# A change to a kernel

A Trainium2 kernel in Tile for eight cores. Each change is traced through the code before it is run; then its result is given, and at the end why.

## The inputs

From the reference program:

~~~python
D_MODEL = 2048
BATCH = 1
SEQ = 256
DEPTH = 2
CTX_LEN = 256
GRID_W = 64
MIX_WIDTH = D_MODEL
F_GROUPS = 4
F_WIDTH = MIX_WIDTH // 4
F_GDIM = F_WIDTH // F_GROUPS
POOL_WINDOWS = (2, 4, 8, 16)
P_GROUPS = len(POOL_WINDOWS)
P_WIDTH = MIX_WIDTH // 4
P_GDIM = P_WIDTH // P_GROUPS
RET_WIDTH = MIX_WIDTH // 2
RET_HEADS = 8
RET_DK = RET_WIDTH // RET_HEADS
RET_CHUNK = 128
N_BRANCH = 3
ROPE_BASE = 10000.0
EPS = 1e-6
F_X_OFF = 0
F_G_OFF = F_X_OFF + F_WIDTH
P_X_OFF = F_G_OFF + F_WIDTH
P_G_OFF = P_X_OFF + P_WIDTH
R_Q_OFF = P_G_OFF + P_WIDTH
R_K_OFF = R_Q_OFF + RET_WIDTH
R_V_OFF = R_K_OFF + RET_WIDTH
R_G_OFF = R_V_OFF + RET_WIDTH
MG_OFF = R_G_OFF + RET_WIDTH
IN_WIDTH = MG_OFF + N_BRANCH * D_MODEL
kernel_name = "hybrid_fourier_pool_retention_dit"
_drawn_inputs = setup_float32
def setup_float32(seed: int = 0) -> dict:
    key = jax.random.key(0)
    ks = jax.random.split(key, 20)
    f32 = jnp.float32
    D = D_MODEL
    def nrm(k, shape, scale):
        return jax.random.normal(k, shape, f32) * scale
    base_decay = (5.0 + jnp.arange(RET_HEADS, dtype=f32)) * math.log(2.0)
    return {
        "x": nrm(ks[0], (BATCH, SEQ, D), 1.0),
        "c": nrm(ks[1], (BATCH, D), 1.0),
        "ctx": nrm(ks[2], (BATCH, CTX_LEN, D), 1.0),
        "c_ctx": nrm(ks[3], (D,), 1.0),
        "w_ada": nrm(ks[4], (DEPTH, D, 3 * D), D ** -0.5),
        "b_ada": nrm(ks[5], (DEPTH, 3 * D), 0.01),
        "norm_g": 1.0 + nrm(ks[6], (DEPTH, D), 0.02),
        "w_in": nrm(ks[7], (DEPTH, D, IN_WIDTH), D ** -0.5),
        "w_fourier": nrm(ks[8], (DEPTH, F_GROUPS, F_GDIM, F_GDIM), F_GDIM ** -0.5),
        "w_pool": nrm(ks[9], (DEPTH, P_GROUPS, P_GDIM, P_GDIM), P_GDIM ** -0.5),
        "pool_scale": 1.0 + nrm(ks[10], (DEPTH, P_WIDTH), 0.02),
        "ret_decay_logit": base_decay[None, None, :] + nrm(ks[11], (DEPTH, 2, RET_HEADS), 0.1),
        "w_up_fourier": nrm(ks[12], (DEPTH, F_WIDTH, D), F_WIDTH ** -0.5),
        "w_up_pool": nrm(ks[13], (DEPTH, P_WIDTH, D), P_WIDTH ** -0.5),
        "w_up_ret": nrm(ks[14], (DEPTH, RET_WIDTH, D), RET_WIDTH ** -0.5),
        "w_out": nrm(ks[15], (DEPTH, D, D), D ** -0.5),
        "final_norm_g": 1.0 + nrm(ks[16], (D,), 0.02),
    }
def setup_float32(seed=0):
    import zlib
    import numpy as np
    out = dict(_drawn_inputs(seed))
    spreads = {}
    factors = {'b_ada': 3.219, 'norm_g': 2.99, 'pool_scale': 7.593, 'final_norm_g': 2.909}
    for name, (base, spread) in spreads.items():
        noise = np.random.default_rng([zlib.crc32(name.encode()), seed]).standard_normal(out[name].shape)
        drawn = base * np.exp(spread * noise) if base else spread * noise
        out[name] = __import__('jax').numpy.asarray(drawn.astype(out[name].dtype))
    for name, factor in factors.items():
        out[name] = (out[name] * factor).astype(out[name].dtype)
    return out
def setup_inputs():
    return {k: jnp.asarray(v).astype(jnp.bfloat16) for k, v in setup_float32(0).items()}
~~~

## The kernel

This version passes the check below.

~~~python
import math
import ml_dtypes
import numpy as np
from concourse import mybir
import concourse.bass as bass
ALL = ("core_a", "core_b", "hbm")
BF = mybir.dt.bfloat16
F32 = mybir.dt.float32
ACT = mybir.ActivationFunctionType
OP = mybir.AluOpType
AX = mybir.AxisListType
RG = [list(range(8))]
N = 256
D = 2048
EPS = 1e-6
DK = 128
def input_shard_spec():
    return {
        "w_up_fourier": (None, None, ALL),
        "w_up_pool": (None, None, ALL),
        "w_up_ret": (None, None, ALL),
        "w_out": (None, None, ALL),
        "ret_decay_logit": (None, None, ALL),
    }
def _constants():
    bf = ml_dtypes.bfloat16
    t = np.arange(N)
    c = np.arange(128)
    ang_n = 2 * np.pi * np.outer(t, t) / N
    ang_c = 2 * np.pi * np.outer(c, c) / 128
    a_mat = np.zeros((8, 128, 2, 512), np.float64)
    b_mat = np.zeros((8, 128, 3, 128), np.float64)
    flag = np.zeros((8, 128, 2), np.float32)
    for r in range(8):
        if r < 4:
            a0, a1 = np.cos(ang_n) / 16, -np.sin(ang_n) / 16
            b_mat[r, :, 0] = np.cos(ang_c) / math.sqrt(128)
            b_mat[r, :, 1] = np.sin(ang_c) / math.sqrt(128)
            flag[r, :, 0] = 1.0
        else:
            w = (2, 4, 8, 16)[r - 4]
            lo, hi = np.clip(t - w // 2, 0, N), np.clip(t + w // 2, 0, N)
            p = ((t[None, :] >= lo[:, None]) & (t[None, :] < hi[:, None])) / (hi - lo)[:, None] - np.eye(N)
            a0, a1 = p.T, np.zeros((N, N))
            b_mat[r, :, 2] = np.eye(128)
            flag[r, :, 1] = 1.0
        a = np.concatenate([a0, a1], axis=1)
        a_mat[r] = a.reshape(2, 128, 512).transpose(1, 0, 2)
    cols = np.stack([N - 1 - c, N - 1 - 128 - c, c, 128 + c], axis=1)
    inv = 10000.0 ** (-np.arange(32) / 32.0)
    pos = np.stack([t // 64, t % 64])
    d = np.arange(128)
    ang = pos[d // 64] * inv[d % 32][:, None]
    rot = np.zeros((128, 128))
    for x in range(128):
        if (x % 64) < 32:
            rot[x, x + 32] = -1
        else:
            rot[x, x - 32] = 1
    cf = np.concatenate([cols, np.cos(ang), np.sin(ang)], axis=1)
    cb = np.concatenate([rot.T, np.eye(128), np.ones((128, 128))], axis=1)
    return dict(
        a=a_mat.reshape(8 * 128, 1024).astype(bf),
        b=b_mat.reshape(8 * 128, 384).astype(bf),
        flag=flag.reshape(8 * 128, 2),
        cf=np.ascontiguousarray(cf, np.float32),
        cb=np.ascontiguousarray(cb).astype(bf),
    )
def kernel(tc, ins, outs):
    with (
        tc.sbuf_pool(name="cst", bufs=1) as cp,
        tc.sbuf_pool(name="wk", bufs=1) as wk,
        tc.sbuf_pool(name="wts", bufs=1) as wp,
        tc.psum_pool(name="ps", bufs=1) as pp,
        tc.manual_schedule(
            engines={mybir.EngineType.PE, mybir.EngineType.SP, mybir.EngineType.DVE, mybir.EngineType.Activation}
        ),
    ):
        _body(tc, ins, outs, cp, wk, wp, pp)
def _body(tc, ins, outs, cp, wk, wp, pp):
    nc = tc.nc
    V, S, PE, SP, G = nc.vector, nc.scalar, nc.tensor, nc.sync, nc.gpsimd
    K = _constants()
    cten = {n: nc.inline_tensor(a, name="cst" + n) for n, a in K.items()}
    i32 = mybir.dt.int32
    x_in, ctx_in = ins["x"], ins["ctx"]
    wv = [ins["w_in"][l].rearrange("(k p) c -> p k c", p=128) for l in range(2)]
    av = [ins["w_ada"][l].rearrange("(k p) c -> p k c", p=128) for l in range(2)]
    def mmt(shape=(128, 512), dt=F32):
        return pp.tile(list(shape), dt, name="mm", tag="mm", bufs=5)
    def aux(shape, dt=F32):
        return pp.tile(list(shape), dt, name="aux", tag="aux", bufs=3)
    def w256(dt=BF, shape=(128, 16, 256), name="w256"):
        return wp.tile(list(shape), dt, name=name, tag="w256", bufs=8)
    def wkt(shape, dt, name, bufs=1):
        return wk.tile(list(shape), dt, name=name, tag=name, bufs=bufs)
    SYNC = mybir.DependencyInfo(mybir.DependencyClass.Sync, mybir.DependencyReason.DATA)
    chain = []
    def ld2(t, src, col, w):
        for h in range(2):
            ks = slice(h * 8, h * 8 + 8)
            ld(t[:, ks], src[:, ks, bass.ds(col, w)])
    def ld(out, in_, depth=2, after=None):
        i = SP.dma_start(out=out, in_=in_)
        if len(chain) >= depth:
            tc.add_manual_dep(i.ins, chain[-depth].ins.name, SYNC, reason="bounded DMA queue")
        if after is not None:
            tc.add_manual_dep(i.ins, after.ins.name, SYNC, reason="the gather goes first")
        chain.append(i)
        return i
    cb = cp.tile([128, 384], BF, name="cb")
    rot, idb, oneb = cb[:, 0:128], cb[:, 128:256], cb[:, 256:384]
    stage = cp.tile([76, 128], BF, name="stage")
    stage2 = cp.tile([4, 128], BF, name="stage2")
    warm_t = cp.tile([128, 3, 2, 256], BF, name="warm_t", tag="tg0", bufs=1)
    warm_in = warm_t[:, 0].rearrange("p a b -> p (a b)")
    V.memset(warm_in, 0.0)
    raw = cp.tile([64, 2048], BF, name="raw", tag="gm10", bufs=1)
    pid = SP.partition_id()
    pid4 = pid % 4
    fpo = pid * 128 + (pid // 4) * 512
    for v, src in enumerate((ctx_in, x_in)):
        ld(raw[v * 32 : v * 32 + 32, :], src[0, bass.ds(pid * 32, 32), :], 3)
    lgt = cp.tile([128, 4], BF, name="lgt")
    S.dma_start(out=lgt[:], in_=ins["ret_decay_logit"].rearrange("l d h -> (l d h)").partition_broadcast(128))
    cc = cp.tile([128, 4], F32, name="cc")
    cf = cp.tile([128, 512], F32, name="cf")
    ccol, cos, sin = cc[:], cf[:, 0:256], cf[:, 256:512]
    S.dma_start(out=stage[0:16, :], in_=ins["c"][0].rearrange("(k p) -> k p", p=128))
    S.dma_start(out=stage[16:32, :], in_=ins["c_ctx"].rearrange("(k p) -> k p", p=128))
    S.dma_start(out=cb[:], in_=cten["cb"][:, :])
    S.dma_start(out=stage[32:64, :], in_=ins["norm_g"].rearrange("l (k p) -> (l k) p", p=128))
    S.dma_start(out=cc[:], in_=cten["cf"][:, 0:4])
    ada = {}
    def load_ada(l, j, depth=2):
        t = ada[l, j] = w256(name="ada")
        for h in range(2):
            ld(t[:, h * 8 : h * 8 + 8], av[l][:, h * 8 : h * 8 + 8, bass.ds(pid * 256 + j * 2048, 256)], depth)
    load_ada(0, 1, 3)
    bav = ins["b_ada"].rearrange("l (j c) -> (l j) c", j=3)
    for k in range(2):
        SP.dma_start(out=stage[64 + k * 6 : 70 + k * 6, :], in_=bav[:, bass.ds(pid * 256 + k * 128, 128)])
    load_ada(0, 0, 3)
    p1w = [None, None]
    def load_p1(l):
        uvk = wp.tile([128, 16, 384], BF, name="uvk", tag="uvk", bufs=1)
        q, rg, fg = (wp.tile([128, 16, 128], BF, name=n, tag="w128", bufs=4) for n in ("wq", "wrg", "wfg"))
        p1w[l] = uvk, q, rg, fg
        order = [
            (uvk[:, :, 256:384], pid * 128 + 3072),
            (q, pid * 128 + 2048),
            (uvk[:, :, 128:256], pid * 128 + 4096),
            (uvk[:, :, 0:128], fpo),
            (rg, pid * 128 + 5120),
            (fg, fpo + 512),
        ]
        if not l:
            order = order[0:2] + order[4:6] + order[2:4]
        for t, c in order:
            for h in range(2):
                ks = slice(h * 8, h * 8 + 8)
                after = yield
                ld(t[:, ks], wv[l][:, ks, bass.ds(c, 128)], 2, after)
    lp = load_p1(0)
    for _ in range(3):
        next(lp)
    gw, upw, outw = {}, {}, {}
    def load_gate(l, b):
        t = gw[l, b] = w256(name="wgate")
        ld2(t, wv[l], pid * 256 + 6144 + b * 2048, 256)
    def load_up(l):
        t = upw[l] = w256(name="wup")
        ld(t[:, 0:4, :], ins["w_up_fourier"][l].rearrange("(k p) c -> p k c", p=128))
        ld(t[:, 4:8, :], ins["w_up_pool"][l].rearrange("(k p) c -> p k c", p=128))
        ld(t[:, 8:16, :], ins["w_up_ret"][l].rearrange("(k p) c -> p k c", p=128))
    def load_out(l):
        t = outw[l] = w256(name="wout")
        src = ins["w_out"][l].rearrange("(k p) c -> p k c", p=128)
        for h in range(2):
            ld(t[:, h * 8 : h * 8 + 8], src[:, h * 8 : h * 8 + 8])
    def rsqrt(out, in_, n):
        n_p, w = out.shape
        xx = wkt([128, w], F32, f"nx{w}", 2)[0:n_p]
        t = wkt([128, w], F32, f"nt{w}", 2)[0:n_p]
        V.tensor_scalar(xx[:], in_, 1.0 / n, EPS, OP.mult, OP.add)
        V.tensor_scalar(out.bitcast(i32), xx[:].bitcast(i32), 1, None, OP.logical_shift_right)
        V.tensor_scalar(out.bitcast(i32), out.bitcast(i32), -1, 0x5F3759DF, OP.mult, OP.add)
        for _ in range(2):
            V.tensor_tensor(t[:], out, out, OP.mult)
            V.scalar_tensor_tensor(t[:], t[:], -0.5, xx[:], OP.mult, OP.mult)
            V.scalar_tensor_tensor(out, t[:], 1.5, out, OP.add, OP.mult)
    def diag_of(cols):
        dg = wkt([128, 2, 128], F32, "dg", 2)
        for tt in range(2):
            V.tensor_scalar(dg[:, tt], idf[:], cols[:, tt : tt + 1], None, OP.mult)
        return dg
    def row_mm(dg):
        rb = aux([128, 256])
        for tt in range(2):
            PE.matmul(rb[:, tt * 128 : (tt + 1) * 128], lhsT=onef[:], rhs=dg[:, tt], start=True, stop=True)
        return rb
    def row_of(cols):
        return row_mm(diag_of(cols))
    def ag(dst, src, stream, pat="R p f -> S p R f"):
        with tc.collective(replica_groups=RG, shared_outs=[dst], sems=1, stream=stream) as cc:
            (recv,) = cc.sems
            inc = cc.remote_dma_broadcast_einops(dst, src, remote_sem=recv, repeat=pat)
            cc.wait_inc(recv, inc, acquire=[dst])
    idf = cp.tile([128, 128], F32, name="idf")
    onef = cp.tile([128, 128], F32, name="onef")
    V.memset(onef[:], 1.0)
    colp = aux([128, 32], BF)
    PE.transpose(colp[:, 0:32], stage[0:32, :], idb[0:32, 0:32])
    sc = cp.tile([128, 2, 16], BF, name="sc")
    dmask, drow, dcol, bmat, psc, xTo = [], [], [], [], [], []
    scr = cp.tile([128, 4, 512], F32, name="scr", tag="gC", bufs=1)
    scd = cp.tile([128, 2, 2, 256], i32, name="scd", tag="gB", bufs=1)
    G.iota(scd[:, 0], [[-128, 2], [1, 256]], base=0, channel_multiplier=-1)
    G.iota(scd[:, 1, 0], [[1, 256]], base=1, channel_multiplier=0)
    G.iota(scd[:, 1, 1], [[-1, 256]], base=256, channel_multiplier=0)
    dif, crow, du, dw = (scr[:, i] for i in range(4))
    G.tensor_copy(dif, scd[:, 0].rearrange("p a b -> p (a b)"))
    G.tensor_scalar(du, dif, 0.0, None, OP.max)
    G.tensor_scalar(dw, dif, 0.0, None, OP.min)
    G.tensor_copy(crow, scd[:, 1].rearrange("p a b -> p (a b)"))
    lx = cp.tile([128, 4], F32, name="lx")
    l1 = cp.tile([128, 4], F32, name="l1")
    lg = cp.tile([128, 4], F32, name="lg")
    nlg = cp.tile([128, 4], F32, name="nlg")
    lsc = cp.tile([128, 1], F32, name="lsc")
    V.memset(lsc[:], -0.5 * math.log(DK))
    V.tensor_scalar(lx[:], lgt[:], -1.0, None, OP.mult)
    V.tensor_tensor(lx[:], lx[:], lgt[:], OP.min)
    V.tensor_scalar(lg[:], lgt[:], 0.0, None, OP.min)
    hT = cp.tile([128, 2, 256, 16], BF, name="hT")
    sqh = cp.tile([64, 2], F32, name="sqh")
    ssq = cp.tile([64, 1], F32, name="ssq")
    rsx = cp.tile([64, 1], F32, name="rsx")
    junk = hT[:].rearrange("p s n k -> p s (n k)")
    V.tensor_tensor_reduce(junk[0:64, 0, 0:1024], raw[:, 0:1024], raw[:, 0:1024], 1.0, 0.0, OP.mult, OP.add, sqh[:, 0:1])
    S.activation(junk[0:64, 1, 0:1024], raw[:, 1024:2048], ACT.Square, accum_out=sqh[:, 1:2])
    S.activation(sc[:].rearrange("p a b -> p (a b)"), colp[:, 0:32], ACT.Silu)
    S.activation(l1[:], lx[:], ACT.Exp)
    S.activation(l1[:], l1[:], ACT.Ln, bias=onef[:, 0:1])
    V.tensor_tensor(ssq[:], sqh[:, 0:1], sqh[:, 1:2], OP.add)
    rsqrt(rsx[:], ssq[:], D)
    V.tensor_scalar(raw[:], raw[:], rsx[:, 0:1], None, OP.mult)
    tp0 = mmt((128, 16, 64), BF)
    mod = [cp.tile([128, 3, 2, 2], F32, name=f"mod{l}") for l in range(2)]
    modp = cp.tile([128, 2, 2, 2], F32, name="modp")
    col = cp.tile([128, 80], F32, name="col")
    def gemv_mm(l, j):
        ps = aux([128, 2, 2])
        for dt in range(2):
            for k in range(16):
                PE.matmul(
                    ps[:, dt, :],
                    lhsT=ada[l, j][:, k, dt * 128 : (dt + 1) * 128],
                    rhs=sc[:, :, k],
                    start=k == 0,
                    stop=k == 15,
                )
        return ps
    def gemv_out(l, j, ps):
        c0 = 64 + l * 3 + j
        for s in range(2):
            dst = mod[l][:, j, :, s] if l or j == 2 else modp[:, :, j, s]
            w = V.tensor_tensor(dst, ps[:, :, 1 - s], col[:, c0 : c0 + 7 : 6], OP.add)
        return w
    def warm(n):
        ps = mmt((128, 512))
        for _ in range(n):
            PE.matmul(ps[:], lhsT=warm_in[:, 0:128], rhs=warm_in, start=True, stop=True)
    ps1 = gemv_mm(0, 1)
    colp2 = aux([128, 76], BF)
    PE.transpose(colp2[:, :], stage[:, :], idb[0:76, 0:76])
    for k in range(16):
        PE.transpose(tp0[:, k, :], raw[:, k * 128 : (k + 1) * 128], idb[0:64, 0:64])
    ps0 = gemv_mm(0, 0)
    warm(16)
    V.tensor_copy(col[:, 0:76], colp2[:])
    gemv_out(0, 1, ps1)
    modw = gemv_out(0, 0, ps0)
    V.tensor_copy(idf[:], idb)
    modg = cp.tile([128, 8, 8], F32, name="modg")
    ag(modg[:], modp[:].rearrange("p t j v -> p (t j v)"), "a")
    lp.send(modw)
    a0 = cp.tile([128, 16, 2], F32, name="a0")
    mg = modg[:].rearrange("p r (t j v) -> p (r t) j v", t=2, j=2)
    g0 = col[:, 32:48].unsqueeze(2).to_broadcast([128, 16, 2])
    V.scalar_tensor_tensor(a0[:], mg[:, :, 1, :], 1.0, g0, OP.add, OP.mult)
    for v in range(2):
        t = wk.tile([128, 16, 32], F32, name="ht", tag="uv", bufs=1)
        pay = wkt([128, 32, 16], BF, f"m{v + 1}", 2 - v)
        V.tensor_tensor(t[:], tp0[:, :, v * 32 : v * 32 + 32], a0[:, :, v].unsqueeze(2).to_broadcast([128, 16, 32]), OP.mult)
        payw = V.tensor_tensor(pay[:].rearrange("p t k -> p k t"), t[:], mg[:, :, 0, v].unsqueeze(2).to_broadcast([128, 16, 32]), OP.add)
        ag(hT[:, v].rearrange("p (r t) k -> p r (t k)", r=8), pay[:].rearrange("p t k -> p (t k)"), "bc"[v])
    V.tensor_tensor(lg[:], lg[:], l1[:], OP.subtract)
    V.tensor_scalar(nlg[:], lg[:], -1.0, None, OP.mult)
    for l in range(2):
        m = cp.tile([128, 512], F32, name=f"dm{l}")
        V.tensor_scalar(m[:], du, lg[:, 2 * l : 2 * l + 1], None, OP.mult)
        V.scalar_tensor_tensor(m[:], dw, nlg[:, 2 * l + 1 : 2 * l + 2], m[:], OP.mult, OP.add)
        S.activation(m[:], m[:], ACT.Exp, bias=lsc[:, 0:1])
        dmask.append(m)
    for l in range(2):
        r = cp.tile([128, 2, 256], F32, name=f"dr{l}")
        w = cp.tile([128, 4], F32, name=f"dc{l}")
        for d in range(2):
            g1_ = lg[:, 2 * l + d : 2 * l + d + 1]
            S.activation(r[:, d], crow[:, d * 256 : d * 256 + 256], ACT.Exp, scale=g1_, bias=lsc[:, 0:1])
            S.activation(w[:, 2 * d : 2 * d + 2], ccol[:, 2 * d : 2 * d + 2], ACT.Exp, scale=g1_)
        drow.append(r)
        dcol.append(w)
    lp.send(payw)
    SP.dma_start(out=cf[:], in_=cten["cf"][:, 4:516])
    SP.dma_start(out=stage2[0:2, :], in_=ins["pool_scale"][:, bass.ds(pid4 * 128, 128)])
    SP.dma_start(out=stage2[2:4, :], in_=ins["norm_g"][1, bass.ds(pid * 256, 256)].rearrange("(k p) -> k p", p=128))
    for _ in lp:
        pass
    cA = cp.tile([128, 2, 512], BF, name="cA")
    cB = cp.tile([128, 3, 128], BF, name="cB")
    flag = cp.tile([128, 2], F32, name="flag")
    SP.dma_start(out=cA[:].rearrange("p a b -> p (a b)"), in_=cten["a"][bass.ds(pid * 128, 128), :])
    SP.dma_start(out=cB[:].rearrange("p a b -> p (a b)"), in_=cten["b"][bass.ds(pid * 128, 128), :])
    SP.dma_start(out=flag[:], in_=cten["flag"][bass.ds(pid * 128, 128), :])
    wfp = cp.tile([128, 2, 2, 128], BF, name="wfp")
    for l in range(2):
        for n, w in enumerate(("w_fourier", "w_pool")):
            SP.dma_start(out=wfp[:, l, n], in_=ins[w][l, bass.ds(pid4, 1)].rearrange("a p c -> p (a c)"))
    for b in range(3):
        load_gate(0, b)
    load_up(0)
    xown = wkt([128, 2, 2, 256], BF, "x1t")
    for s, src in enumerate((ctx_in, x_in)):
        ld(xown[:, s], src[0, :, bass.ds(pid * 256, 256)].rearrange("(t p) c -> p t c", p=128))
    load_ada(0, 2)
    load_ada(1, 1)
    load_ada(1, 2)
    load_out(0)
    load_ada(1, 0)
    lp = load_p1(1)
    for _ in lp:
        pass
    fgrow = cp.tile([128, 256], BF, name="fgrow")
    SP.dma_start(out=fgrow[:], in_=ins["final_norm_g"][bass.ds(pid * 256, 256)].partition_broadcast(128))
    for b in range(3):
        load_gate(1, b)
    load_up(1)
    load_out(1)
    def channel_matrices():
        c3 = aux([128, 4], BF)
        PE.transpose(c3[:, :], stage2[:, :], idb[0:4, 0:4])
        V.tensor_copy(col[:, 76:80], c3[:])
        for l in range(2):
            ps = aux([128, 2, 128])
            PE.matmul(ps[:, 0], lhsT=cB[:, 0], rhs=wfp[:, l, 0], start=True, stop=False)
            PE.matmul(ps[:, 0], lhsT=cB[:, 2], rhs=wfp[:, l, 1], start=False, stop=True)
            PE.matmul(ps[:, 1], lhsT=cB[:, 1], rhs=wfp[:, l, 0], start=True, stop=True)
            b = cp.tile([128, 2, 128], BF, name=f"bm{l}")
            V.tensor_copy(b[:], ps[:])
            bmat.append(b)
            p = cp.tile([128, 1], F32, name=f"psc{l}")
            V.tensor_scalar(p[:], col[:, 76 + l : 77 + l], flag[:, 1:2], flag[:, 0:1], OP.mult, OP.add)
            psc.append(p)
    def own_residual():
        for s in range(2):
            tp = aux([128, 2, 256], BF)
            for dt in range(2):
                for tt in range(2):
                    PE.transpose(
                        tp[:, dt, tt * 128 : (tt + 1) * 128], xown[:, s, tt, dt * 128 : (dt + 1) * 128], idb
                    )
            t = cp.tile([128, 2, 256], BF, name=f"xTo{s}")
            V.tensor_copy(t[:], tp[:])
            xTo.append(t)
    def colmm(w, h, n):
        ps = mmt((128, n))
        for k in range(16):
            PE.matmul(ps[:], lhsT=w(k), rhs=h(k), start=k == 0, stop=k == 15)
        return ps
    def rope_a(ps):
        kb = wkt([128, 256], BF, "ropeb", 2)
        S.activation(kb[:], ps, ACT.Copy)
        t1 = wkt([128, 256], F32, "rope1", 2)
        V.tensor_tensor(t1[:], ps, cos, OP.mult)
        return kb, t1
    def rope_b(kb, t1, name):
        rp = aux([128, 256])
        PE.matmul(rp[:], lhsT=rot, rhs=kb[:], start=True, stop=True)
        t2 = wkt([128, 256], F32, "rope2", 1)
        V.tensor_tensor(t2[:], rp[:], sin, OP.mult)
        o = wkt([128, 256], BF, name, 1)
        V.tensor_tensor(o[:], t1[:], t2[:], OP.add)
        return o
    def state_mm(l, ktok, vtok):
        kd = wkt([128, 2, 2, 128], BF, "kd", 1)
        for jt in range(2):
            for d in range(2):
                V.tensor_scalar(kd[:, d, jt], ktok(jt), dcol[l][:, 2 * d + jt : 2 * d + jt + 1], None, OP.mult)
        def rest():
            sp = aux([128, 2, 128])
            for d in range(2):
                for jt in range(2):
                    PE.matmul(sp[:, d], lhsT=kd[:, d, jt], rhs=vtok(jt), start=jt == 0, stop=jt == 1)
            st = wkt([128, 2, 128], BF, "state", 1)
            S.activation(st[:], sp[:], ACT.Copy)
            return st
        return rest
    def mixers(l, s, kT, qT, uv, srg, sfg, state, gz, streams):
        z = wkt([128, len(gz), 2, 256 // len(gz)], BF, f"z{s}", 1)
        sp = aux([128, 512])
        for jt in range(2):
            PE.matmul(
                sp[:, jt * 256 : (jt + 1) * 256], lhsT=kT[:, jt * 128 : (jt + 1) * 128], rhs=qT[:], start=True, stop=True
            )
        pm = wkt([128, 512], BF, "pm", 1)
        V.tensor_tensor(pm[:], sp[:], dmask[l][:], OP.mult)
        if state is not None:
            qd = wkt([128, 2, 256], BF, "qd", 1)
            for d in range(2):
                V.tensor_tensor(qd[:, d], qT[:], drow[l][:, d], OP.mult)
        ua = aux([128, 512])
        for tt in range(2):
            PE.matmul(ua[:], lhsT=uv[:, tt, 0:128], rhs=cA[:, tt, :], start=tt == 0, stop=tt == 1)
        uab = wkt([128, 512], BF, "uab", 1)
        S.activation(uab[:], ua[:], ACT.Copy)
        yield
        op = aux([128, 256])
        for jt in range(2):
            PE.matmul(
                op[:],
                lhsT=uv[:, jt, 128:256],
                rhs=pm[:, jt * 256 : (jt + 1) * 256],
                start=jt == 0,
                stop=state is None and jt == 1,
            )
        if state is not None:
            for d in range(2):
                PE.matmul(op[:], lhsT=state[:, d], rhs=qd[:, d], start=False, stop=d == 1)
        sq = wkt([128, 256], BF, "sqo", 1)
        S.activation(sq[:], op[:], ACT.Square)
        zf = aux([128, 256])
        for t in range(2):
            PE.matmul(zf[:], lhsT=bmat[l][:, t], rhs=uab[:, t * 256 : (t + 1) * 256], start=t == 0, stop=t == 1)
        yield
        so = aux([128, 2])
        for tt in range(2):
            PE.matmul(so[:, tt : tt + 1], lhsT=sq[:, tt * 128 : (tt + 1) * 128], rhs=oneb[:, 0:1], start=True, stop=True)
        rr = wkt([128, 2], F32, "rrm", 2)
        rsqrt(rr[:], so[:], DK)
        dg = diag_of(rr)
        halves = lambda ap: ap.rearrange("p (h n) -> p h n", h=len(gz))
        V.scalar_tensor_tensor(z[:, :, 0], halves(zf[:]), psc[l][:, 0:1], halves(sfg), OP.mult, OP.mult)
        osr = wkt([128, 256], F32, "osr", 1)
        V.tensor_tensor(osr[:], op[:], srg, OP.mult)
        yield
        rb = row_mm(dg)
        n = 256 // len(gz)
        for i, g in enumerate(gz):
            V.tensor_tensor(z[:, i, 1], rb[:, i * n : i * n + n], osr[:, i * n : i * n + n], OP.mult)
            ag(g[:], z[:, i].rearrange("p a b -> p (a b)"), streams[i])
    def gates(l, h, tg, order):
        for b, dt in order:
            ps = mmt((128, 256))
            for k in range(16):
                PE.matmul(ps[:], lhsT=gw[l, b][:, k, dt * 128 : (dt + 1) * 128], rhs=h(k), start=k == 0, stop=k == 15)
                if k == 7:
                    yield
            S.activation(tg[:, b, dt, :], ps[:], ACT.Tanh, scale=0.5)
            yield
    def run(gen, n=10**6):
        for _ in range(n):
            if next(gen, StopIteration) is StopIteration:
                return
    def up(l, gz, tg, gm, dts, streams):
        for g, dtg in enumerate(dts):
            m = wkt([128, len(dtg), 256], BF, f"m{len(dtg)}", 3 - len(dtg))
            for i, dt in enumerate(dtg):
                ps = mmt((128, 2, 256))
                pr = mmt((128, 256))
                for dst, k0, k1 in ((ps[:, 0], 0, 4), (ps[:, 1], 4, 8), (pr[:], 8, 16)):
                    for k in range(k0, k1):
                        rhs = gz[:, k, 0:256] if k < 8 else gz[:, k - 8, 256:512]
                        PE.matmul(
                            dst, lhsT=upw[l][:, k, dt * 128 : (dt + 1) * 128], rhs=rhs, start=k == k0, stop=k == k1 - 1
                        )
                t0 = wkt([128, 256], BF, "mt0", 2)
                t1 = wkt([128, 256], BF, "mt1", 2)
                t2 = wkt([128, 256], BF, "mt2", 2)
                V.scalar_tensor_tensor(t0[:], tg[:, 0, dt], 1.0, ps[:, 0], OP.add, OP.mult)
                V.scalar_tensor_tensor(t1[:], tg[:, 1, dt], 1.0, ps[:, 1], OP.add, OP.mult)
                V.tensor_tensor(t0[:], t0[:], t1[:], OP.add)
                V.scalar_tensor_tensor(t2[:], tg[:, 2, dt], 1.0, pr[:], OP.add, OP.mult)
                V.tensor_tensor(m[:, i], t0[:], t2[:], OP.add)
            ag(gm[g][:], m[:].rearrange("p a b -> p (a b)"), streams[g])
            yield
    gh = [cp.tile([128, 2, 2], F32, name=f"gh{l}") for l in range(2)]
    a1 = cp.tile([128, 2, 2], F32, name="a1")
    def out0(s, gm, x1, ssg, stream):
        ps = mmt((128, 2, 256))
        sq = wkt([128, 2, 256], BF, "qd", 1)
        for dt in range(2):
            for j, k in enumerate(list(range(0, 16, 2)) + list(range(1, 16, 2))):
                PE.matmul(
                    ps[:, dt],
                    lhsT=outw[0][:, k, dt * 128 : (dt + 1) * 128],
                    rhs=gm(k),
                    start=j == 0,
                    stop=j == 15,
                )
        for dt in range(2):
            V.scalar_tensor_tensor(x1[:, dt], ps[:, dt], gh[0][:, dt, s : s + 1], xTo[s][:, dt], OP.mult, OP.add)
            S.activation(sq[:, dt], x1[:, dt], ACT.Square)
        yield
        pss = aux([128, 2])
        for tt in range(2):
            for dt in range(2):
                PE.matmul(
                    pss[:, tt : tt + 1],
                    lhsT=sq[:, dt, tt * 128 : (tt + 1) * 128],
                    rhs=oneb[:, 0:1],
                    start=dt == 0,
                    stop=dt == 1,
                )
        ssp = wkt([128, 2], F32, f"ssp{s}", 1)
        V.tensor_copy(ssp[:], pss[:])
        ag(ssg[:], ssp[:], stream)
    def norm1(s, ssg, x1, gx, stream):
        rr = wkt([128, 2], F32, "rrn", 2)
        V.tensor_reduce(rr[:], ssg[:].rearrange("p r t -> p t r"), AX.X, OP.add)
        rq = wkt([128, 2], F32, "rrm", 2)
        rsqrt(rq[:], rr[:], D)
        dg = diag_of(rq)
        yield
        rb = row_mm(dg)
        pay = wkt([128, 2, 256], BF, f"pay{s}", 1)
        t = wkt([128, 2, 256], F32, "hn", 1)
        for dt in range(2):
            V.scalar_tensor_tensor(t[:, dt], x1[:, dt], a1[:, dt, s : s + 1], rb[:], OP.mult, OP.mult)
            V.tensor_scalar(pay[:, dt], t[:, dt], mod[1][:, 0, dt, s : s + 1], None, OP.add)
        ag(gx[:], pay[:].rearrange("p a b -> p (a b)"), stream)
    def gbuf(tag, w=512):
        return cp.tile([128, 8, w], BF, name=tag, tag=tag, bufs=1)
    gz = [gbuf("gB"), gbuf("gA")]
    gmx = gbuf("gC")
    gmc = [gbuf(f"gm1{d}", 256) for d in range(2)]
    x1 = [cp.tile([128, 2, 256], F32, name=f"x1{s}") for s in range(2)]
    tg = [cp.tile([128, 3, 2, 256], BF, name=f"tg{s}") for s in range(2)]
    ssg = [cp.tile([128, 8, 2], F32, name=f"ssg{s}") for s in range(2)]
    uvk, wq, wrg, wfg = p1w[0]
    hs = lambda k, v: hT[:, v, :, k]
    hj = lambda k: hT[:, :, :, k].rearrange("p s n -> p (s n)")
    kps = mmt((128, 512))
    for v in range(2):
        for k in range(16):
            PE.matmul(
                kps[:, v * 256 : v * 256 + 256], lhsT=uvk[:, k, 256:384], rhs=hs(k, v), start=k == 0, stop=k == 15
            )
    kTc = wkt([128, 256], BF, "kT0")
    S.activation(kTc[:], kps[:, 0:256], ACT.Copy)
    rk = rope_a(kps[:, 256:512])
    for l in range(2):
        for jt in range(2):
            dg_ = dmask[l][:, jt * 384 : jt * 384 + 128]
            V.scalar_tensor_tensor(dg_, idf[:], DK**-0.5, dg_, OP.mult, OP.add)
    qps = colmm(lambda k: wq[:, k, :], hj, 512)
    qTc = wkt([128, 256], BF, "qT0")
    S.activation(qTc[:], qps[:, 0:256], ACT.Copy)
    rq_ = rope_a(qps[:, 256:512])
    ps = colmm(lambda k: wrg[:, k, :], hj, 512)
    srg = wkt([128, 512], BF, "srg")
    S.activation(srg[:], ps[:], ACT.Silu)
    kTx = rope_b(*rk, "kT1")
    qTx = rope_b(*rq_, "qT1")
    ps = colmm(lambda k: wfg[:, k, :], hj, 512)
    sfg = wkt([128, 512], BF, "sfg")
    S.activation(sfg[:], ps[:], ACT.Silu)
    channel_matrices()
    ktp = aux([128, 2, 128], BF)
    for jt in range(2):
        PE.transpose(ktp[:, jt], kTc[:, jt * 128 : (jt + 1) * 128], idb)
    uv = wkt([128, 4, 256], BF, "uv")
    def uvmm(t, lhs, w, dst, eng):
        ps = mmt((128, 256))
        for k in range(16):
            PE.matmul(ps[:], lhsT=lhs(k), rhs=w(k), start=k == 0, stop=k == 15)
        if eng:
            V.tensor_copy(dst, ps[:])
        else:
            S.activation(dst, ps[:], ACT.Copy)
    for t in range(4):
        uvmm(
            t,
            lambda k: hT[:, t // 2, (t % 2) * 128 : (t % 2) * 128 + 128, k],
            lambda k: uvk[:, k, 0:256],
            uv[:, t],
            t % 2,
        )
        if t == 1:
            st0 = state_mm(0, lambda jt: ktp[:, jt], lambda jt: uv[:, jt, 128:256])
    state = st0()
    mx = mixers(0, 1, kTx, qTx, uv[:, 2:4], srg[:, 256:512], sfg[:, 256:512], state, [gz[1]], "b")
    mc = mixers(0, 0, kTc, qTc, uv[:, 0:2], srg[:, 0:256], sfg[:, 0:256], None, [gz[0]], "c")
    ORD = [(b, dt) for b in range(3) for dt in range(2)]
    gx_f = gates(0, lambda k: hs(k, 1), tg[1], ORD)
    gc_f = gates(0, lambda k: hs(k, 0), tg[0], ORD)
    next(mx)
    run(gx_f, 1)
    next(mx)
    run(gx_f, 1)
    next(mx)
    run(gx_f, 2)
    run(mx)
    next(mc)
    run(gx_f, 1)
    next(mc)
    run(gx_f, 1)
    next(mc)
    run(gx_f, 2)
    run(mc)
    run(gx_f)
    own_residual()
    run(up(0, gz[1], tg[1], [gmx], [(0, 1)], "d"))
    run(gc_f, 2)
    gemv_out(0, 2, gemv_mm(0, 2))
    V.tensor_scalar(gh[0][:], mod[0][:, 2], 0.5, None, OP.mult)
    run(gc_f, 4)
    gemv_out(1, 1, gemv_mm(1, 1))
    gemv_out(1, 2, gemv_mm(1, 2))
    V.tensor_scalar(gh[1][:], mod[1][:, 2], 0.5, None, OP.mult)
    for dt in range(2):
        V.tensor_scalar(a1[:, dt], mod[1][:, 1, dt], 1.0, col[:, 78 + dt : 79 + dt], OP.add, OP.mult)
    ox = out0(1, lambda k: gmx[:, k // 2, (k % 2) * 256 : (k % 2) * 256 + 256], x1[1], ssg[1], "b")
    next(ox)
    run(gc_f, 1)
    run(ox)
    gemv_out(1, 0, gemv_mm(1, 0))
    run(gc_f, 3)
    gxb = gbuf("gA")
    nx = norm1(1, ssg[1], x1[1], gxb, "a")
    next(nx)
    run(gc_f, 1)
    run(nx)
    run(gc_f)
    run(up(0, gz[0], tg[0], gmc, [(0,), (1,)], "cd"))
    uvk, wq, wrg, wfg = p1w[1]
    hx = lambda k: gxb[:, k // 2, (k % 2) * 256 : (k % 2) * 256 + 256]
    kps = colmm(lambda k: uvk[:, k, 256:384], hx, 256)
    rk = rope_a(kps[:])
    qps = colmm(lambda k: wq[:, k, :], hx, 256)
    rq_ = rope_a(qps[:])
    oc = out0(0, lambda k: gmc[k % 2][:, k // 2, :], x1[0], ssg[0], "b")
    next(oc)
    kTx = rope_b(*rk, "kT1")
    uv = wkt([128, 4, 256], BF, "uv")
    for t in range(2):
        uvmm(t, lambda k: hx(k)[:, t * 128 : (t + 1) * 128], lambda k: uvk[:, k, 0:256], uv[:, t], 0)
        if t == 0:
            run(oc)
            qTx = rope_b(*rq_, "qT1")
    ps = colmm(lambda k: wrg[:, k, :], hx, 256)
    srg = wkt([128, 512], BF, "srg")
    S.activation(srg[:, 0:256], ps[:], ACT.Silu)
    ps = colmm(lambda k: wfg[:, k, :], hx, 256)
    sfg = wkt([128, 512], BF, "sfg")
    S.activation(sfg[:, 0:256], ps[:], ACT.Silu)
    ORD1 = [(b, dt) for dt in range(2) for b in range(3)]
    g1 = gates(1, hx, tg[1], ORD1)
    run(g1, 2)
    gcb = gbuf("gB")
    nx = norm1(0, ssg[0], x1[0], gcb, "c")
    next(nx)
    run(g1, 1)
    run(nx)
    run(g1, 3)
    hc = lambda k: gcb[:, k // 2, (k % 2) * 256 : (k % 2) * 256 + 256]
    for t in range(2):
        uvmm(t, lambda k: hc(k)[:, t * 128 : (t + 1) * 128], lambda k: uvk[:, k, 128:384], uv[:, 2 + t], 0)
    st1 = state_mm(1, lambda jt: uv[:, 2 + jt, 128:256], lambda jt: uv[:, 2 + jt, 0:128])
    run(g1, 1)
    state = st1()
    gzb = [gbuf(f"gm1{d}", 256) for d in range(2)]
    mx = mixers(1, 1, kTx, qTx, uv[:, 0:2], srg[:, 0:256], sfg[:, 0:256], state, gzb, "bc")
    next(mx)
    run(g1, 1)
    next(mx)
    run(g1, 1)
    next(mx)
    run(g1, 2)
    run(mx)
    run(g1)
    scn = cp.tile([128, 2, 8, 256], BF, name="gmb", tag="gC", bufs=1)
    gmb = [scn[:, d] for d in range(2)]
    def up1(tt):
        ts = slice(tt * 128, (tt + 1) * 128)
        m = wkt([128, 2, 128], BF, "m1", 2)
        for dt in range(2):
            ps = mmt((128, 3, 128))
            for b, k0, k1 in ((0, 0, 4), (1, 4, 8), (2, 8, 16)):
                for k in range(k0, k1):
                    PE.matmul(
                        ps[:, b],
                        lhsT=upw[1][:, k, dt * 128 : (dt + 1) * 128],
                        rhs=gzb[tt][:, k % 8, (k // 8) * 128 : (k // 8) * 128 + 128],
                        start=k == k0,
                        stop=k == k1 - 1,
                    )
            t3 = wkt([128, 3, 128], BF, "mt3", 2)
            V.scalar_tensor_tensor(t3[:], tg[1][:, :, dt, ts], 1.0, ps[:], OP.add, OP.mult)
            V.tensor_tensor(t3[:, 0], t3[:, 0], t3[:, 1], OP.add)
            V.tensor_tensor(m[:, dt], t3[:, 0], t3[:, 2], OP.add)
        ag(gmb[tt], m[:].rearrange("p a b -> p (a b)"), "da"[tt])
    def out1(tt):
        pso = mmt((128, 256))
        for k in range(16):
            PE.matmul(
                pso[:],
                lhsT=gmb[tt][:, k // 2, (k % 2) * 128 : (k % 2) * 128 + 128],
                rhs=outw[1][:, k, :],
                start=k == 0,
                stop=k == 15,
            )
        x2 = wkt([128, 256], F32, "rope1", 2)
        V.tensor_tensor(x2[:], pso[:], gr[:], OP.mult)
        V.tensor_tensor(x2[:], x2[:], x1t[:, tt], OP.add)
        pay = wkt([128, 258], BF, "payf", 2)
        junk = wkt([128, 256], BF, "sqo", 1)
        S.activation(junk[:], x2[:], ACT.Square, accum_out=pay[:, 256:258].bitcast(F32))
        V.tensor_tensor(pay[:, 0:256], x2[:], fgrow[:], OP.mult)
        gf = wp.tile([128, 8, 258], BF, name="gf", tag="w256", bufs=8)
        ag(gf[:].bitcast(F32), pay[:].bitcast(F32), "bc"[tt])
        return gf
    def store(tt, gf):
        rr = wkt([128, 1], F32, "rrf", 2)
        rq = wkt([128, 1], F32, "rqf", 2)
        V.tensor_reduce(rr[:], gf[:, :, 256:258].bitcast(F32).rearrange("p r t -> p t r"), AX.X, OP.add)
        rsqrt(rq[:], rr[:], D)
        ob = wp.tile([128, 8, 256], BF, name="ob", tag="w128", bufs=4)
        V.tensor_scalar(ob[:, 0:5], gf[:, 0:5, 0:256], rq[:, 0:1], None, OP.mult)
        S.activation(ob[:, 5:8], gf[:, 5:8, 0:256], ACT.Copy, scale=rq[:, 0:1])
        SP.dma_start(out=outs[0][0, tt * 128 : (tt + 1) * 128, :], in_=ob[:].rearrange("p a b -> p (a b)"))
    up1(0)
    up1(1)
    gr = wkt([128, 256], F32, "grow")
    rb = row_of(gh[1][:, :, 1])
    V.tensor_copy(gr[:], rb[:])
    x1t = wk.tile([128, 2, 256], F32, name="x1t", tag="x1t", bufs=1)
    for tt in range(2):
        tp = aux([128, 256])
        for dt in range(2):
            PE.transpose(tp[:, dt * 128 : (dt + 1) * 128], x1[1][:, dt, tt * 128 : (tt + 1) * 128], idf[:])
        V.tensor_copy(x1t[:, tt], tp[:])
    gf0 = out1(0)
    gf1 = out1(1)
    store(0, gf0)
    store(1, gf1)
~~~

## The check

Each version is built for the chip and then run in the instruction-level simulator with its race detector on. The run must end, and the outputs must be finite and agree with the reference within bounds. A version can fail by a data race, a semaphore race, a deadlock, NaN or inf, wrong values, a read of memory that it has not written, or a refusal by the build. The simulator fills memory that was never written with NaN and refuses most reads of bytes that still belong to an earlier tile. Tile gives a tile its slot at its first write; tiles of one tag take their slots in the order in which the code first writes them, while other ready work may be reordered; a deadlock over slots is found when the kernel is built.

## Change 1, to the kernel above

~~~diff
--- before.py
+++ after.py
@@ -57,7 +57,12 @@
             rot[x, x + 32] = -1
         else:
             rot[x, x - 32] = 1
-    cf = np.concatenate([cols, np.cos(ang), np.sin(ang)], axis=1)
+    def comp(f):
+        t = np.zeros((128, 64))
+        t[:64, :4] = f(ang[:64, ::64])
+        t[64:] = f(ang[64:, :64])
+        return t
+    cf = np.concatenate([cols, comp(np.cos), comp(np.sin)], axis=1)
     cb = np.concatenate([rot.T, np.eye(128), np.ones((128, 128))], axis=1)
     return dict(
         a=a_mat.reshape(8 * 128, 1024).astype(bf),
@@ -142,42 +147,97 @@
         SP.dma_start(out=stage[64 + k * 6 : 70 + k * 6, :], in_=bav[:, bass.ds(pid * 256 + k * 128, 128)])
     load_ada(0, 0, 3)
     p1w = [None, None]
+    gw, upw, outw, own = {}, {}, {}, {}
+    def halves_of(name, t, src, depth=2):
+        for h in range(2):
+            ks = slice(h * 8, h * 8 + 8)
+            after = yield f"{name}.{h}"
+            ld(t[:, ks], src(ks), depth, after)
     def load_p1(l):
         uvk = wp.tile([128, 16, 384], BF, name="uvk", tag="uvk", bufs=1)
         q, rg, fg = (wp.tile([128, 16, 128], BF, name=n, tag="w128", bufs=4) for n in ("wq", "wrg", "wfg"))
         p1w[l] = uvk, q, rg, fg
         order = [
-            (uvk[:, :, 256:384], pid * 128 + 3072),
-            (q, pid * 128 + 2048),
-            (uvk[:, :, 128:256], pid * 128 + 4096),
-            (uvk[:, :, 0:128], fpo),
-            (rg, pid * 128 + 5120),
-            (fg, fpo + 512),
+            ("k", uvk[:, :, 256:384], pid * 128 + 3072),
+            ("q", q, pid * 128 + 2048),
+            ("v", uvk[:, :, 128:256], pid * 128 + 4096),
+            ("u", uvk[:, :, 0:128], fpo),
+            ("rg", rg, pid * 128 + 5120),
+            ("fg", fg, fpo + 512),
         ]
         if not l:
             order = order[0:2] + order[4:6] + order[2:4]
-        for t, c in order:
-            for h in range(2):
-                ks = slice(h * 8, h * 8 + 8)
-                after = yield
-                ld(t[:, ks], wv[l][:, ks, bass.ds(c, 128)], 2, after)
-    lp = load_p1(0)
-    for _ in range(3):
-        next(lp)
-    gw, upw, outw = {}, {}, {}
+        for n, t, c in order:
+            yield from halves_of(f"{n}{l}", t, lambda ks: wv[l][:, ks, bass.ds(c, 128)], 2 if l else 3)
+            if n + str(l) == "q0":
+                small_loads_0()
+    def small_loads_0():
+        SP.dma_start(out=cft[:], in_=cten["cf"][:, 4:132])
+        SP.dma_start(out=stage2[0:2, :], in_=ins["pool_scale"][:, bass.ds(pid4 * 128, 128)])
+        SP.dma_start(
+            out=stage2[2:4, :], in_=ins["norm_g"][1, bass.ds(pid * 256, 256)].rearrange("(k p) -> k p", p=128)
+        )
     def load_gate(l, b):
         t = gw[l, b] = w256(name="wgate")
-        ld2(t, wv[l], pid * 256 + 6144 + b * 2048, 256)
+        yield from halves_of(f"g{l}{b}", t, lambda ks: wv[l][:, ks, bass.ds(pid * 256 + 6144 + b * 2048, 256)])
+    def load_ada_late(l, j):
+        t = ada[l, j] = w256(name="ada")
+        yield from halves_of(f"a{l}{j}", t, lambda ks: av[l][:, ks, bass.ds(pid * 256 + j * 2048, 256)])
     def load_up(l):
         t = upw[l] = w256(name="wup")
-        ld(t[:, 0:4, :], ins["w_up_fourier"][l].rearrange("(k p) c -> p k c", p=128))
-        ld(t[:, 4:8, :], ins["w_up_pool"][l].rearrange("(k p) c -> p k c", p=128))
-        ld(t[:, 8:16, :], ins["w_up_ret"][l].rearrange("(k p) c -> p k c", p=128))
+        for n, k0, k1 in (("fourier", 0, 4), ("pool", 4, 8), ("ret", 8, 16)):
+            after = yield f"up{l}.{n}"
+            ld(t[:, k0:k1, :], ins["w_up_" + n][l].rearrange("(k p) c -> p k c", p=128), 2, after)
     def load_out(l):
         t = outw[l] = w256(name="wout")
         src = ins["w_out"][l].rearrange("(k p) c -> p k c", p=128)
-        for h in range(2):
-            ld(t[:, h * 8 : h * 8 + 8], src[:, h * 8 : h * 8 + 8])
+        yield from halves_of(f"out{l}", t, lambda ks: src[:, ks])
+    def bulk():
+        yield from load_p1(0)
+        SP.dma_start(out=cA[:].rearrange("p a b -> p (a b)"), in_=cten["a"][bass.ds(pid * 128, 128), :])
+        SP.dma_start(out=cB[:].rearrange("p a b -> p (a b)"), in_=cten["b"][bass.ds(pid * 128, 128), :])
+        SP.dma_start(out=flag[:], in_=cten["flag"][bass.ds(pid * 128, 128), :])
+        for l in range(2):
+            for n, w in enumerate(("w_fourier", "w_pool")):
+                SP.dma_start(out=wfp[:, l, n], in_=ins[w][l, bass.ds(pid4, 1)].rearrange("a p c -> p (a c)"))
+        for b in range(3):
+            yield from load_gate(0, b)
+        yield from load_up(0)
+        own["x"] = wkt([128, 2, 2, 256], BF, "x1t")
+        for s, src in enumerate((ctx_in, x_in)):
+            after = yield f"own.{s}"
+            ld(own["x"][:, s], src[0, :, bass.ds(pid * 256, 256)].rearrange("(t p) c -> p t c", p=128), 2, after)
+        yield from load_ada_late(0, 2)
+        yield from load_ada_late(1, 1)
+        yield from load_ada_late(1, 2)
+        yield from load_out(0)
+        yield from load_ada_late(1, 0)
+        yield from load_p1(1)
+        SP.dma_start(out=fgrow[:], in_=ins["final_norm_g"][bass.ds(pid * 256, 256)].partition_broadcast(128))
+        for b in range(3):
+            yield from load_gate(1, b)
+        yield from load_up(1)
+        yield from load_out(1)
+    cft = cp.tile([128, 128], F32, name="cft")
+    cA = cp.tile([128, 2, 512], BF, name="cA")
+    cB = cp.tile([128, 3, 128], BF, name="cB")
+    flag = cp.tile([128, 2], F32, name="flag")
+    wfp = cp.tile([128, 2, 2, 128], BF, name="wfp")
+    fgrow = cp.tile([128, 256], BF, name="fgrow")
+    loads = bulk()
+    pending = [next(loads)]
+    def pull(label, after=None):
+        while True:
+            here = pending[0] == label
+            pending[0] = loads.send(after if here else None) if pending[0] != "out1.1" else finish(after if here else None)
+            if here:
+                return
+    def finish(after):
+        try:
+            loads.send(after)
+        except StopIteration:
+            return None
+    pull("k0.0")
     def rsqrt(out, in_, n):
         n_p, w = out.shape
         xx = wkt([128, w], F32, f"nx{w}", 2)[0:n_p]
@@ -284,7 +344,7 @@
     V.tensor_copy(idf[:], idb)
     modg = cp.tile([128, 8, 8], F32, name="modg")
     ag(modg[:], modp[:].rearrange("p t j v -> p (t j v)"), "a")
-    lp.send(modw)
+    pull("k0.1", modw)
     a0 = cp.tile([128, 16, 2], F32, name="a0")
     mg = modg[:].rearrange("p r (t j v) -> p (r t) j v", t=2, j=2)
     g0 = col[:, 32:48].unsqueeze(2).to_broadcast([128, 16, 2])
@@ -312,42 +372,17 @@
             S.activation(w[:, 2 * d : 2 * d + 2], ccol[:, 2 * d : 2 * d + 2], ACT.Exp, scale=g1_)
         drow.append(r)
         dcol.append(w)
-    lp.send(payw)
-    SP.dma_start(out=cf[:], in_=cten["cf"][:, 4:516])
-    SP.dma_start(out=stage2[0:2, :], in_=ins["pool_scale"][:, bass.ds(pid4 * 128, 128)])
-    SP.dma_start(out=stage2[2:4, :], in_=ins["norm_g"][1, bass.ds(pid * 256, 256)].rearrange("(k p) -> k p", p=128))
-    for _ in lp:
-        pass
-    cA = cp.tile([128, 2, 512], BF, name="cA")
-    cB = cp.tile([128, 3, 128], BF, name="cB")
-    flag = cp.tile([128, 2], F32, name="flag")
-    SP.dma_start(out=cA[:].rearrange("p a b -> p (a b)"), in_=cten["a"][bass.ds(pid * 128, 128), :])
-    SP.dma_start(out=cB[:].rearrange("p a b -> p (a b)"), in_=cten["b"][bass.ds(pid * 128, 128), :])
-    SP.dma_start(out=flag[:], in_=cten["flag"][bass.ds(pid * 128, 128), :])
-    wfp = cp.tile([128, 2, 2, 128], BF, name="wfp")
-    for l in range(2):
-        for n, w in enumerate(("w_fourier", "w_pool")):
-            SP.dma_start(out=wfp[:, l, n], in_=ins[w][l, bass.ds(pid4, 1)].rearrange("a p c -> p (a c)"))
-    for b in range(3):
-        load_gate(0, b)
-    load_up(0)
-    xown = wkt([128, 2, 2, 256], BF, "x1t")
-    for s, src in enumerate((ctx_in, x_in)):
-        ld(xown[:, s], src[0, :, bass.ds(pid * 256, 256)].rearrange("(t p) c -> p t c", p=128))
-    load_ada(0, 2)
-    load_ada(1, 1)
-    load_ada(1, 2)
-    load_out(0)
-    load_ada(1, 0)
-    lp = load_p1(1)
-    for _ in lp:
-        pass
-    fgrow = cp.tile([128, 256], BF, name="fgrow")
-    SP.dma_start(out=fgrow[:], in_=ins["final_norm_g"][bass.ds(pid * 256, 256)].partition_broadcast(128))
-    for b in range(3):
-        load_gate(1, b)
-    load_up(1)
-    load_out(1)
+    pull("q0.0", payw)
+    pull("v1.1")
+    for i in range(2):
+        G.tensor_copy(
+            cf[0:64, i * 256 : i * 256 + 256].rearrange("p (r c) -> p r c", c=64),
+            cft[0:64, 64 * i : 64 * i + 4].unsqueeze(2).to_broadcast([64, 4, 64]),
+        )
+        G.tensor_copy(
+            cf[64:128, i * 256 : i * 256 + 256].rearrange("p (r c) -> p r c", c=64),
+            cft[64:128, 64 * i : 64 * i + 64].unsqueeze(1).to_broadcast([64, 4, 64]),
+        )
     def channel_matrices():
         c3 = aux([128, 4], BF)
         PE.transpose(c3[:, :], stage2[:, :], idb[0:4, 0:4])
@@ -369,7 +404,7 @@
             for dt in range(2):
                 for tt in range(2):
                     PE.transpose(
-                        tp[:, dt, tt * 128 : (tt + 1) * 128], xown[:, s, tt, dt * 128 : (dt + 1) * 128], idb
+                        tp[:, dt, tt * 128 : (tt + 1) * 128], own["x"][:, s, tt, dt * 128 : (dt + 1) * 128], idb
                     )
             t = cp.tile([128, 2, 256], BF, name=f"xTo{s}")
             V.tensor_copy(t[:], tp[:])
@@ -526,7 +561,7 @@
         ssp = wkt([128, 2], F32, f"ssp{s}", 1)
         V.tensor_copy(ssp[:], pss[:])
         ag(ssg[:], ssp[:], stream)
-    def norm1(s, ssg, x1, gx, stream):
+    def norm1(s, ssg, x1, gx, stream, anchor):
         rr = wkt([128, 2], F32, "rrn", 2)
         V.tensor_reduce(rr[:], ssg[:].rearrange("p r t -> p t r"), AX.X, OP.add)
         rq = wkt([128, 2], F32, "rrm", 2)
@@ -537,8 +572,11 @@
         pay = wkt([128, 2, 256], BF, f"pay{s}", 1)
         t = wkt([128, 2, 256], F32, "hn", 1)
         for dt in range(2):
-            V.scalar_tensor_tensor(t[:, dt], x1[:, dt], a1[:, dt, s : s + 1], rb[:], OP.mult, OP.mult)
-            V.tensor_scalar(pay[:, dt], t[:, dt], mod[1][:, 0, dt, s : s + 1], None, OP.add)
+            V.tensor_tensor(t[:, dt], x1[:, dt], rb[:], OP.mult)
+            w = S.activation(
+                pay[:, dt], t[:, dt], ACT.Identity, bias=mod[1][:, 0, dt, s : s + 1], scale=a1[:, dt, s : s + 1]
+            )
+        pull(anchor, w)
         ag(gx[:], pay[:].rearrange("p a b -> p (a b)"), stream)
     def gbuf(tag, w=512):
         return cp.tile([128, 8, w], BF, name=tag, tag=tag, bufs=1)
@@ -576,7 +614,6 @@
     ps = colmm(lambda k: wfg[:, k, :], hj, 512)
     sfg = wkt([128, 512], BF, "sfg")
     S.activation(sfg[:], ps[:], ACT.Silu)
-    channel_matrices()
     ktp = aux([128, 2, 128], BF)
     for jt in range(2):
         PE.transpose(ktp[:, jt], kTc[:, jt * 128 : (jt + 1) * 128], idb)
@@ -599,6 +636,7 @@
         )
         if t == 1:
             st0 = state_mm(0, lambda jt: ktp[:, jt], lambda jt: uv[:, jt, 128:256])
+    channel_matrices()
     state = st0()
     mx = mixers(0, 1, kTx, qTx, uv[:, 2:4], srg[:, 256:512], sfg[:, 256:512], state, [gz[1]], "b")
     mc = mixers(0, 0, kTc, qTc, uv[:, 0:2], srg[:, 0:256], sfg[:, 0:256], None, [gz[0]], "c")
@@ -636,11 +674,10 @@
     run(gc_f, 1)
     run(ox)
     gemv_out(1, 0, gemv_mm(1, 0))
-    run(gc_f, 3)
+    run(gc_f, 2)
     gxb = gbuf("gA")
-    nx = norm1(1, ssg[1], x1[1], gxb, "a")
+    nx = norm1(1, ssg[1], x1[1], gxb, "a", "u1.0")
     next(nx)
-    run(gc_f, 1)
     run(nx)
     run(gc_f)
     run(up(0, gz[0], tg[0], gmc, [(0,), (1,)], "cd"))
@@ -662,21 +699,20 @@
     ps = colmm(lambda k: wrg[:, k, :], hx, 256)
     srg = wkt([128, 512], BF, "srg")
     S.activation(srg[:, 0:256], ps[:], ACT.Silu)
+    gcb = gbuf("gB")
+    nx = norm1(0, ssg[0], x1[0], gcb, "c", "out1.0")
+    next(nx)
+    run(nx)
     ps = colmm(lambda k: wfg[:, k, :], hx, 256)
     sfg = wkt([128, 512], BF, "sfg")
     S.activation(sfg[:, 0:256], ps[:], ACT.Silu)
     ORD1 = [(b, dt) for dt in range(2) for b in range(3)]
     g1 = gates(1, hx, tg[1], ORD1)
-    run(g1, 2)
-    gcb = gbuf("gB")
-    nx = norm1(0, ssg[0], x1[0], gcb, "c")
-    next(nx)
-    run(g1, 1)
-    run(nx)
-    run(g1, 3)
+    run(g1, 4)
     hc = lambda k: gcb[:, k // 2, (k % 2) * 256 : (k % 2) * 256 + 256]
     for t in range(2):
         uvmm(t, lambda k: hc(k)[:, t * 128 : (t + 1) * 128], lambda k: uvk[:, k, 128:384], uv[:, 2 + t], 0)
+    pull("out1.1")
     st1 = state_mm(1, lambda jt: uv[:, 2 + jt, 128:256], lambda jt: uv[:, 2 + jt, 0:128])
     run(g1, 1)
     state = st1()
~~~

### Trace

1. The diff, in order.
 - `_constants`: `cf` goes from [128, 516] to [128, 132], with compact cos and sin tables.
 - Loaders: `load_p1`, `load_gate`, `load_up`, `load_out` and the later ada loads are generators under `bulk()`, driven by `pull(label, after)`. They touch tags uvk (1 slot), w128 (4) and w256 (8). New tile `cft` [128,128] F32; `cA`, `cB`, `flag`, `wfp` and `fgrow` are allocated earlier; `own["x"]` replaces `xown`.
 - `lp.send(modw)` becomes `pull("k0.1", modw)`.
 - `lp.send(payw)` and the whole block of loads after it become `pull("q0.0", payw)` and `pull("v1.1")`. Four `G.tensor_copy` build `cf`.
 - `own_residual` reads `own["x"]`.
 - `norm1`: gains `anchor`, a V multiply and an ACT `Identity`, then `pull(anchor, w)`.
 - `channel_matrices()` moves after the four `uvmm` calls.
 - Layer 0: gate steps are redistributed, anchor `"u1.0"`.
 - Layer 1: `norm1(0, ...)` moves between the `wrg` and `wfg` products, anchor `"out1.0"`; then `run(g1, 4)` and `pull("out1.1")`.

2. Tables. `pos[d // 64]` is t//64 for d below 64 and t%64 above. `ang[:64, ::64]` is [64,4], one angle per grid row; `ang[64:, :64]` is [64,64]. Width is 4+64+64 = 132, and `cten["cf"][:, 4:132]` is 128 columns, matching `cft`. The copies broadcast column 64i+r over c on partitions 0-63, and columns 64i to 64i+63 over r on 64-127. Every byte of `cos` and `sin` is written, and the zero padding in columns 4-63 is not read. Operands are F32 in SBUF, legal for GpSimd; the Trainium skill's GPSIMD page gives core k partitions 16k to 16k+15, and each copy stays on its own partitions. `cft` is loaded by `small_loads_0()` inside `pull("v1.1")`, ahead of the copies in the code. Closed.

3. `pull` at its first trips. `pending = [next(loads)]` holds "k0.0". `pull("k0.0")` finds `here` true, sends, the generator performs `ld` for k0.0 and stops at the yield "k0.1"; the call returns. So a pull performs the loads up to and including its label, and no labelled load after it. `pull("k0.1", modw)` leaves "q0.0" pending; `pull("q0.0", payw)` leaves "q0.1".

4. A middle trip, `pull("v1.1")`. It runs q0.1, the small loads, rg0, fg0, v0, u0, then the constants, three gates, up0, own, ada(0,2), ada(1,1), ada(1,2), out0, ada(1,0), and enters `load_p1(1)`. For l = 1 the order is not permuted: k, q, v, u, rg, fg. It stops after v1.1 with "u1.0" pending. Thus written in layer 1's tiles at this point: `uvk` columns 128:384 and `wq`, all 16 k. Unwritten: `uvk` columns 0:128, `wrg`, `wfg`. The tiles for these exist in `p1w[1]`.

5. The next pull is in `norm1(1, ..., "u1.0")`, reached by `run(nx)`. "u1.0" equals the label at once: one `ld` writes `uvk[:, 0:8, 0:128]`, the generator yields "u1.1", and `pull` returns. Is any other pull made before layer 1 uses its weights? After `run(nx)` come `run(gc_f)`, `run(up(0, gz[0], ...))`, `uvk, wq, wrg, wfg = p1w[1]`, the k and q products, `out0` and the two `uvmm` calls. None contains a pull.

6. The k product reads `uvk[:, k, 256:384]`, written by k1.0 and k1.1. The q product reads `wq`, written by q1.0 and q1.1. Both are good. `uvmm(t, ..., lambda k: uvk[:, k, 0:256], ...)` runs k from 0 to 15. At k = 0 and 7, columns 0:128 come from u1.0 and 128:256 from v1.0. At k = 8, columns 128:256 come from v1.1, but columns 0:128 belong to u1.1, which is still pending. At k = 15 likewise.

7. Could Tile order that read behind a later load? Dependencies follow the trace: the u1.1 write is recorded after the read, so it is write-after-read and must wait for the read. The read at k = 8..15 therefore meets bytes this tile has not written. The slot is the single uvk slot, whose columns 0:128 at k = 8..15 hold layer 0's u0.1 data, which is another tile's data.

8. Next, `ps = colmm(lambda k: wrg[:, k, :], hx, 256)`. Who writes `wrg` of layer 1? Only rg1.0 and rg1.1, after u1.1. The pull that reaches them is `pull("out1.0", w)` inside `norm1(0, ...)`, and `nx = norm1(0, ...)` stands below the `wrg` product. So the whole tile is read before its first write, and by the slot rule it has no slot yet at that read. This is stronger than step 6, as no byte of the tile has a writer in front of the reader.

9. `wfg` is read after `run(nx)`. That pull runs u1.1, rg1, fg1, `fgrow`, three gates, up1 and out1.0, so `wfg` and `gw[1, b]` are written in time. `pull("out1.1")` takes the `finish` branch, catches StopIteration and returns; `outw[1]` is complete before `out1`. The two faults are confined to u1.1 and rg1.

10. Slots of w256: the ninth tile ada(1,2) follows ada(0,1); out0 follows ada(0,0); ada(1,0), the gates of layer 1, up1 and out1 take slots given up by layer 0 gates, up0 or ada tiles. All those readers come before `norm1(0)` in the code. No cycle shows there.

11. `norm1` arithmetic: x1·rb, then ACT computes `func(scale * in + bias)` with [128,1] F32 scale and bias, per the Trainium skill's ScalarE page. The result is x1·rb·a1 + mod, as before. V has one PSUM input, `rb`. `gcb` takes tag gB after `up(0, gz[0], ...)`, the last reader of `gz[0]`. `ssg[0]` is gathered by `run(oc)` earlier. Closed.

12. `channel_matrices` now follows `state_mm`'s reads of `ktp` and still precedes `next(mx)`, which uses `bmat`; `cB`, `wfp`, `flag` and `stage2` are loaded by `pull("v1.1")`. `own["x"]` is set there too, before `own_residual`. Closed.

13. Weighing: two reads are placed ahead of their writes in the code, on every schedule: `uvk[:, 8:16, 0:128]` and all of `wrg` in layer 1. A missing slot for `wrg` may surface at build time, and the `uvk` read in the simulator; both are the same kind of fault. A scheduler that waited for `wrg`'s slot would look like a deadlock, a smaller possibility. The forecast is a read of memory not written or still holding another tile's data.

Verdict before the run: it reads memory that it has not written, or goes out of bounds (chance of passing: 3 in 100).

### Result

The version read memory that it had not written, or went out of bounds.

~~~text
concourse.bass_interp.WorkerFailure: Worker process crashed during simulation: 1 (exit code 1), 3 (exit code 1), 4 (exit code 1), 5 (exit code 1), 6 (exit code 1), 7 (exit code 1), 8 (exit code 1)
Worker 1 raised RuntimeError: Attempt to read data for sbuf tensor uvk_404 (id: 68) accessed memory that's potentially conflicting with
- uvk_141 (line 157, id: 22)
(The other workers' errors are in this exception's `raised`, and on stderr.)
~~~

## Trying a fix

Steps 6 and 7 found it: `uvk_404` is layer 1's `uvk`, whose u1.1 half is still pending when `uvmm` reads columns still belonging to `uvk_141`, layer 0's. Step 8 adds `wrg`. One pull through "rg1.1" after `norm1(1, ...)` supplies both and keeps the u1.0 anchor.

~~~diff
--- before.py
+++ after.py
@@ -680,4 +680,5 @@
     next(nx)
     run(nx)
+    pull("rg1.1")
     run(gc_f)
     run(up(0, gz[0], tg[0], gmc, [(0,), (1,)], "cd"))
~~~

The new pull writes u1.1, rg1.0 and rg1.1 before the layer 1 products read them. `wrg` takes the w128 slot of layer 0's `wq`, whose reads are long past, so no cycle over slots appears. Pending then stands at "fg1.0", which the pull for "out1.0" still passes before `wfg` is read. The remaining risk is a second fault in the moved layer 1 norm, its gather or its values, which the crash hid. Chance of passing: 86 in 100.

The patched version passed the check.

The run passes and confirms that with u1.1, rg1.0 and rg1.1 in front of their readers the outputs agree with the reference; the patched version was not run on a chip. The patch cures the fault and gives up no part of the change: "u1.0" keeps its anchor. Raising the anchor itself to "rg1.1" would also place the loads, but would tie rg1.1, not u1.0, to `w`. The `wrg` half had no run of its own.

## Why change 1 failed

The deciding rule comes from the code: a load not yet pulled is traced after the read, so nothing makes the read wait for it. In the passing kernel, `for _ in lp: pass` drained `load_p1(1)` before any layer 1 read. A chip would be harmed too: by the code's order, the `uvmm` matmuls would use layer 0 weights for columns 0:128 in half of the k range.

The trace in hindsight. Steps 6 and 7 decided it, and step 8 found the second read. Recounted, the half split at k = 8 and the load order hold. The result settles the doubt in step 13: the build accepted the program, and the simulator stopped at `uvk`, so `wrg` does not show in the printed message.

The order in step 10 holds as well: recounted, `gates(0, ...)`, `up(0, ...)` and the `gemv_mm` calls all precede `norm1(0, ...)` in the code.

To carry over. When up-front loads become a generator pulled by label, list for each consumer the last label pulled before it in program order, and check that every load it reads, both halves included, lies at or before that label.
